# A change to a kernel

A Trainium2 kernel in Tile. Each change is traced through the code before it is run; then its result is given, and at the end why.

## The inputs

From the reference program:

~~~python
D_MODEL = 1024
BATCH = 1
SEQ = 512
DEPTH = 2
CHUNK = 128
A_HEADS = 4
A_HEAD_DIM = D_MODEL // 8
A_WIDTH = A_HEADS * A_HEAD_DIM
POOL_WINDOWS = (2, 4, 8, 16)
POOL_GROUPS = len(POOL_WINDOWS)
POOL_DIM = D_MODEL // 8
B_WIDTH = POOL_GROUPS * POOL_DIM
MIX_WIDTH = A_WIDTH + B_WIDTH
IN_WIDTH = 2 * A_WIDTH + B_WIDTH
CONV_DIM = D_MODEL
CONV_WIDTH = 31
FFN_DIM = ((8 * D_MODEL // 3 + 127) // 128) * 128
FFN_CONV_WIDTH = 3
DEEPNORM_ALPHA = (2 * DEPTH) ** 0.25
DEEPNORM_BETA = (8 * DEPTH) ** -0.25
ADA_INIT = 0.5
LN_EPS = 1e-5
N_EVEN = (DEPTH + 1) // 2
N_ODD = DEPTH // 2
_first_inputs = first_inputs
_narrow_inputs = first_inputs
GRID_W = 64
CTX_LEN = 256
HEAD_DIM = 64
MIX_WIDTH_2 = D_MODEL
A_HEADS_2 = MIX_WIDTH_2 // (2 * HEAD_DIM)
A_WIDTH_2 = A_HEADS_2 * HEAD_DIM
DECAY_LORA = 64
ICLR_LORA = 64
GATE_LORA = 128
B_HEADS = MIX_WIDTH_2 // (2 * HEAD_DIM)
B_KV_HEADS = 2
WINDOW = 128
BLOCK = 128
C_HEADS = MIX_WIDTH_2 // (2 * HEAD_DIM)
NA_KH = 8
def setup_inputs(seed=0):
    out = dict(first_inputs(seed))
    for name, value in second_inputs(seed + 1).items():
        if name != "x":
            out[name + "_2"] = value
    return out
def setup_inputs(seed=0):
    import zlib
    import numpy as np
    out = dict(_drawn_inputs(seed))
    spreads = {}
    factors = {'g_post_mix_2': 2.832,
     'g_post_ff_2': 2.887,
     'a_w2_2': 8.0,
     'a_a0_2': 5.018,
     'a_gn_w_2': 4.969,
     'a_gn_b_2': 8.0,
     'b_sink_2': 8.0,
     'c_rpb_2': 5.148,
     'd_q_gain_2': 8.0,
     'd_k_gain_2': 8.0}
    for name, (base, spread) in spreads.items():
        noise = np.random.default_rng([zlib.crc32(name.encode()), seed]).standard_normal(out[name].shape)
        drawn = base * np.exp(spread * noise) if base else spread * noise
        out[name] = __import__('jax').numpy.asarray(drawn.astype(out[name].dtype))
    for name, factor in factors.items():
        out[name] = (out[name] * factor).astype(out[name].dtype)
    return out
~~~

## The kernel

This version passes the check below. Parts that the changes do not touch are left out, as marked.

~~~python
# ... lines 1 to 6 stand in the diff
from concourse import mybir
F32 = mybir.dt.float32
F32R = mybir.dt.float32r
I32 = mybir.dt.int32
BF16 = mybir.dt.bfloat16
AF = mybir.ActivationFunctionType
ALU = mybir.AluOpType
AX = mybir.AxisListType
PSUM = bass.MemoryType.PSUM
MUL, ADD, SUB = ALU.mult, ALU.add, ALU.subtract
D = 1024
KD = 8
S = 512
# ... lines 20 to 34 left out
DECAY = float(np.exp(-0.5))
class Consts:
    def __init__(self):
        self.parts, self.at, self.n = [], {}, 0
    def put(self, name, a):
        a = np.asarray(a, np.float32)
        self.at[name] = (self.n, a.shape[1])
        self.n += a.shape[1]
        self.parts.append(a)
    def array(self):
        return np.ascontiguousarray(np.concatenate(self.parts, 1))
def host_consts():
# ... lines 47 to 53 stand in the diff
    ic = np.ones((4, 2, 8), np.float32)
    for g, w in enumerate(WINDOWS):
        h = w // 2
        t = np.arange(S)
        c = (np.minimum(t + h, S) - np.maximum(t - h, 0)).astype(np.float32)
        ic[g, 0] = np.float32(1) / c[:8]
        ic[g, 1] = np.float32(1) / c[-8:]
    c1.put("ic", np.repeat(ic.reshape(1, 64), 128, 0))
    f = p % 64
    inv = (np.float32(ROPE_BASE) ** (-np.arange(16, dtype=np.float32) / np.float32(16))).astype(np.float32)
    t = np.arange(S)
    pos = np.where((f < 32)[:, None], t[None] // GRID_W, t[None] % GRID_W).astype(np.float32)
    ang = (pos * inv[f % 16][:, None]).astype(np.float32).astype(np.float64)
    c3.put("cos", np.cos(ang))
    c3.put("sin", np.sin(ang))
    perm = np.zeros((128, 128))
# ... lines 70 to 74 left out
    c3.put("perm", perm)
    q, k = np.arange(128)[:, None], np.arange(128)[None]
    c2.put("prev", np.where(k >= q, 0, NEG))
    c2.put("next", np.where(k <= q, 0, NEG))
    t, u = (p % 64)[:, None], np.arange(64)[None]
    c4.put("eye", t == u)
    c4.put("mn0", u < t)
    c4.put("mn1", u > t)
    c4.put("mq0", t <= u)
    c4.put("mq1", t >= u)
    c4.put("dg", t // 16 == u // 16)
    c4.put("lo", np.concatenate([(t // 16 > u // 16) & (p[:, None] // 64 == q) for q in range(2)], 1))
    c4.put("dg2", p[:, None] // 16 == p[None] // 16)
    c6.put("reset", np.repeat(np.arange(T2)[None] % 64 != 0, 128, 0))
    c6.put("heads", p[:, None] // 64 == p[None] // 64)
    t = p % 64
    c5.put("colmask", np.where((np.arange(64)[None] >= np.clip(t - 8, 0, 48)[:, None])
                               & (np.arange(64)[None] < np.clip(t - 8, 0, 48)[:, None] + 16), 0, NEG))
    return [c0, c1, c2, c3, c4, c5, c6]
def bcast(ap, n):
    return bass.AP(tensor=ap.tensor, offset=ap.offset, ap=[[0, n]] + [list(d) for d in ap.ap])
class Kernel:
    WB, WT = (5, 5, 2), ("whi", "wlo", "wraw")
    ntmp = 6
    nhid = 8
    todo = []
# ... lines 101 to 103 left out
    ngate = ((2, 2), (1, 1))
    def __init__(self, tc, ap, consts):
# ... lines 106 to 109 left out
        self.wp = self.pool("wp")
        self.small = self.pool("small")
        self.nacc = self.pool("nacc")
        self.vp2 = self.pool("vec2")
        self.hp = self.pool("hT")
        self.vec, self.c = {}, {}
# ... lines 116 to 123 left out
    def cols(self, group, names, pool=None):
        nc = self.nc
        rows = []
        for name, v in names:
            f = v
            nd = len(v.shape)
# ... lines 130 to 132 left out
            rows.append((name, f.rearrange("(r c) -> r c", c=128), f.shape[0] // 128))
        total = sum(r[2] for r in rows)
        out = (pool or self.vp).tile([128, total], F32, name=f"vec_{group}")
# ... lines 136 to 138 left out
        for name, f, r in rows:
            self.vec[name] = out[:, pos:pos + r]
            a = 0
            while a < r:
                m = min(r - a, 128 - (pos + a) % 128)
                flat.append((pos + a, f[a:a + m, :], m))
                a += m
            pos += r
        while done < total:
            m = min(128, total - done)
            raw = self.wp.tile([128, 128], F32, tag="vraw", name=f"vr_{group}{done}", bufs=2)
            for q, f, k in flat:
                if done <= q < done + m:
                    nc.sync.dma_start(raw[q - done:q - done + k, :], f)
            t = self.ps.tile([128, 128], F32, tag="tr", name=f"vt_{group}{done}", bufs=2)
# ... lines 154 to 204 stand in the diff
        nc.tensor.transpose(t[:KD * m], c.rearrange("p m n -> p (m n)"), self.c["ident"])
        rows = self.wp.tile([128, 128], F32, tag="vraw", name="gater", bufs=2)
        nc.scalar.copy(rows[:KD * m], t[:KD * m])
        nc.sync.dma_start(dst.rearrange("m (r c) -> (m r) c", c=128), rows[:KD * m])
# ... lines 209 to 224 stand in the diff
                    nc.vector.tensor_scalar(m[:, x, k], m[:, x, k], 1.0, None, op0=ADD)
            yield m
    def fill(self):
        if self.todo:
            self.todo.pop(0)()
    def split(self, hi, lo, src, eng=None):
        nc = self.nc
        (nc.scalar.copy if eng is None else eng.tensor_copy)(hi, src)
        nc.vector.tensor_tensor(lo, src, hi, SUB)
    def weights(self, src, shape, name, scale=None, eng=None):
        nc = self.nc
        tile = lambda i, dt: self.wp.tile(shape, dt, tag=self.WT[i], name=f"{self.WT[i]}_{name}", bufs=self.WB[i])
        raw = tile(2, F32)
        nc.sync.dma_start(raw, src)
        if scale is not None:
            (eng or nc.vector).tensor_tensor(raw, raw, scale, MUL)
        hi, lo = tile(0, F32R), tile(1, F32R)
        nc.scalar.copy(hi, raw)
        (eng or nc.vector).tensor_tensor(lo, raw, hi, SUB)
        return hi, lo
    def w_up(self, w, c0, name, eng=None):
        return self.weights(w[:, c0:c0 + 128].rearrange("(k p) c -> p k c", p=128), [128, KD, 128], name, None, eng)
    def w_down(self, w, r0, c0, name, gate=None, eng=None):
        return self.weights(w[r0:r0 + 256, c0:c0 + 512].rearrange("(k p) c -> p k c", p=128), [128, 2, 512], name,
                            None if gate is None else gate[:, None, c0:c0 + 512].to_broadcast([128, 2, 512]), eng)
# ... lines 250 to 257 left out
    def up(self, out, w, hT, t0, n):
# ... lines 259 to 261 left out
        for a in range(0, n, m):
            for k in range(KD):
                self.mm3(out[:, a:a + m], (w[0][:, k, :], w[1][:, k, :]),
                         self.cols_of(hT, k, t0 + a, m), k == 0, k == KD - 1)
    def mm(self, out, a, b, **k):
        return self.nc.tensor.matmul(out, a, b, **k)
    def tr(self, out, x):
        return self.nc.tensor.transpose(out, x, self.c["ident"])
    def to_hT(self, hT, n, nt, t0, G, B, ks=range(KD)):
        nc = self.nc
        self.nhalf = 4
        for a in range(0, nt, 2):
            for k in ks:
                p = self.ps.tile([128, 256], F32, tag="tr", name="hTps", bufs=2)
                for t in range(2):
                    nc.tensor.transpose(p[:, 128 * t:128 * t + 128], n[:, a + t, 128 * k:128 * k + 128], self.c["ident"])
# ... lines 278 to 312 left out
        nc.scalar.activation(a, a, AF.Identity, bias=mv[:, 2:3], scale=mv[:, 1:2])
# ... lines 314 to 333 left out
    def down(self, w, src, acc, first, done=None, nt=NT, gate=None, x=None, eng=None):
        nc = self.nc
        n = len(src)
        piece = lambda half: [self.w_down(w, src[2 * i][2], 512 * half, "dn", gate, eng) for i in range(n // 2)]
        def part(t, half, ws):
            p = self.ps.tile([128, 512], F32, tag=self.dn[0], name="dnps", bufs=self.dn[1])
            for i, e in enumerate(src):
                wt = ws[i // 2]
                hi, lo, c = (*e[0:2], 128 * t) if t < NT or len(e) == 3 else (*e[3:5], 128 * (t - NT))
                self.mm3(p, (hi[:, c:c + 128], lo[:, c:c + 128]),
                         (wt[0][:, i % 2, :], wt[1][:, i % 2, :]), i == 0, i == n - 1)
            c = slice(512 * half, 512 * half + 512)
            if not first:
                nc.vector.tensor_tensor(acc[:, t, c], p, acc[:, t, c], ADD)
            elif x is None:
                nc.scalar.copy(acc[:, t, c], p)
            else:
                nc.vector.scalar_tensor_tensor(acc[:, t, c], x[:, t, c], ALPHA, p, op0=MUL, op1=ADD)
# ... lines 352 to 367 left out
    def tmp(self, name, n=S, dt=F32):
        return self.act.tile([128, n], dt, tag="tmp", name=name, bufs=self.ntmp)
    def mmps(self, name):
        return self.ps.tile([128, 512], F32, tag="mm", name=name, bufs=4)
# ... lines 372 to 377 left out
        acc = self.acc = self.new_acc()
# ... lines 379 to 402 left out
    def mixer0(self, ws, hT, done, gate, x):
# ... lines 404 to 421 left out
        wsp = self.ps.tile([128, 512], F32, tag="tr", name="wsps", bufs=2)
        for h in range(4):
            nc.tensor.transpose(wsp[:, 128 * h:128 * h + 128], wsr[:, 128 * h:128 * h + 128], self.c["ident"])
        wsT = self.tmp("wsT")
        nc.vector.tensor_copy(wsT, wsp)
        rs = self.ps.tile([128, 512], F32, tag="tr", name="rsps", bufs=2)
        nc.tensor.matmul(rs, self.c["ones"], wsT, start=True, stop=True)
        R = bsr
# ... lines 430 to 440 left out
            m = self.ps.tile([128, NT, 128], F32, tag="tr", name="mixps", bufs=2)
# ... lines 442 to 490 left out
        acc = self.new_acc()
# ... lines 492 to 494 left out
    def mixer1(self, hT, done, gate, x):
# ... lines 496 to 498 left out
        H = 15
# ... lines 500 to 513 left out
        def convs(*groups):
            for group in groups:
                todo = [(f, [k for k in [H] * (f not in taps_pe) + [k for k in range(31) if k != H] + [H] * (f in taps_pe)
# ... lines 517 to 531 left out
        def rounded(f):
# ... lines 533 to 538 left out
            wf = dw.rearrange("p (k f) -> p f k", f=KD)[:, f, :]
# ... lines 540 to 544 left out
        def conv_pe(f, zh, zl, wh, wl):
            p = self.mmps("cvacc")
            taps = taps_pe[f]
            for k in taps:
                dg = [self.act.tile([128, 128], F32R, tag=f"dg{x}", name="dg", bufs=3) for x in range(2)]
                nc.scalar.activation(dg[0], self.c["ident"], AF.Copy, scale=wh.bitcast(F32)[:, k:k + 1])
                nc.scalar.activation(dg[1], self.c["ident"], AF.Copy, scale=wl[:, k:k + 1])
                self.mm3(p, dg, (zh[:, k:k + S], zl[:, k:k + S]), k == taps[0], k == taps[-1])
            nc.scalar.activation(zc[f], p, AF.Identity, bias=db[:, f:f + 1])
# ... lines 554 to 556 left out
        for j, f in enumerate(order):
            gated(f)
            if f in taps_pe:
                parts.append((f, *rounded(f)))
            for _ in range(14 if j else 0):
                next(taps)
            if j >= 6:
                conv_pe(*parts.pop(0))
                for _ in range(12 if j == 6 else 24):
                    next(taps, None)
        ztok = self.new_acc()
        st = self.vp.tile([128, NT, 4, 6], F32, name="cvst")
        def to_tokens(pair):
            ps = []
            for t in range(0, NT, 2):
                p = self.mmps("cvt")
                for u in range(2):
                    for i, f in enumerate(pair):
                        nc.tensor.transpose(p[:, 256 * u + 128 * i:256 * u + 128 * i + 128], zc[f][:, 128 * (t + u):128 * (t + u) + 128],
                                            self.c["ident"])
                ps.append((t, p))
            return pair, ps
        def stats(j, pair, ps):
            for t, p in ps:
                for u in range(2):
                    nc.vector.bn_stats(st[:, t + u, j, :], p[:, 256 * u:256 * u + 256])
                zt = ztok.rearrange("p t (f c) -> p t f c", c=128)[:, t:t + 2, pair[0]:pair[1] + 1:pair[1] - pair[0]]
                nc.scalar.copy(zt, p.rearrange("p (t f c) -> p t f c", t=2, f=2))
        conv_pe(*parts.pop(0))
        assert not self.todo
# ... lines 587 to 593 stand in the diff
        var = self.vp.tile([128, NT], F32, name="cvvar")
        nc.vector.tensor_copy(var, mv[:, :, 1])
        self.rsqrt(var, var, LN_EPS)
        nc.vector.scalar_tensor_tensor(mv[:, :, 2], mv[:, :, 0], -1.0, var, op0=MUL, op1=MUL)
        for t in range(NT):
# ... lines 599 to 601 left out
            else:
                nc.scalar.activation(a, a, AF.Identity, bias=mv[:, t, 2:3], scale=var[:, t:t + 1])
        src = [self.hid(f) + (128 * f,) for f in range(KD)]
        for a in range(0, NT, 2):
            for f in range(KD):
                p = self.ps.tile([128, 256], F32, tag="tr", name="cvb", bufs=2)
                for t in range(2):
                    nc.tensor.transpose(p[:, 128 * t:128 * t + 128], ztok[:, a + t, 128 * f:128 * f + 128], self.c["ident"])
                o = self.tmp("cvs", 256)
                nc.scalar.activation(o, p, AF.Silu, bias=self.vec["cv_lnb"][:, f:f + 1], scale=self.vec["cv_lng"][:, f:f + 1])
                c = slice(128 * a, 128 * a + 256)
                self.split(src[f][0][:, c], src[f][1][:, c], o, nc.vector)
        acc = self.new_acc()
        with self.tc.issue_after(last.ins):
            self.down(w_out, src[:4], acc, True, gate=gate, x=x)
        self.down(w_out, src[4:], acc, False, done, gate=gate)
        return acc
    def block1(self, xd):
        nc, ap = self.nc, self.ap
        es = ExitStack()
        self.act = self.pool("act1", es)
# ... lines 623 to 640 stand in the diff
        for q in range(2):
            m0 = next(first)
            if q == 0:
                nc.sync.dma_start(x, ap["x"][0].rearrange("(t p) c -> p t c", p=128))
            self.to_hT(hT, x, NT, 0, m0[:, 1], m0[:, 0], range(4 * q, 4 * q + 4))
            ws += [self.w_down(ap["ab_w_in"][0], 256 * i, 512, "inv") for i in (2 * q, 2 * q + 1)]
        self.cols("b", [("sgu_g", ap["ab_sgu_ln_g"]), ("sgu_b", ap["ab_sgu_ln_b"]), ("pool_scale", ap["ab_pool_scale"])]
                  + [(f"ffn_b{i}", ap["ffn_ada_b"][i]) for i in range(2)]
                  + [(f"mix_lg{i}", ap["mix_ln_g"][i]) for i in range(2)]
                  + [(f"mix_lb{i}", ap["mix_ln_b"][i]) for i in range(2)])
        n = x
# ... lines 652 to 659 stand in the diff
            self.cols("d", [(n, ap[a][i]) for i in range(2) for n, a in ((f"ffn_dw{i}", "ffn_dw"), (f"ffn_db{i}", "ffn_dw_b"))])
# ... lines 661 to 669 stand in the diff
                self.to_hT(hT, n, NT, 0, *GB)
                self.new_x(x, n, *rows)
            rows = self.rows_gb(ap[f"{part}_ln_g"][i], ap[f"{part}_ln_b"][i])
# ... lines 673 to 684 stand in the diff
                self.ln(t, acc)
                if k == 3:
                    a = acc[:, t, :]
                    nc.vector.tensor_tensor(x[:, t, :], a, rows[0], MUL)
                    nc.vector.tensor_tensor(x[:, t, :], x[:, t, :], rows[1], ADD)
                    nc.sync.dma_start(xd[t], x[:, t, :])
                    self.rms(a, x[:, t, :])
            f = (lambda *a: self.ffn1(i, *a)) if part == "ffn" else (partial(self.mixer0, ws), self.mixer1)[i]
            n = f(hT, done, gate, x)
            assert not self.todo
        es.close()
        return n
    def rms_stats(self, src, junk):
        mv = self.small.tile([128, 3], F32, tag="mv", name="mv", bufs=4)
        self.nc.scalar.activation(junk, src, AF.Square, accum_out=mv[:, 0:1])
        self.rsqrt(mv[:, 1:2], mv[:, 0:1], RMS_EPS, 1.0 / D)
# ... lines 701 to 703 left out
    def post2(self, t, acc, gg, src, dst, norm):
        nc = self.nc
        a = acc[:, t, :]
        x = self.act.tile([128, D], F32, tag="xt", name="xt", bufs=self.nxt)
        nc.sync.dma_start(x, src)
        junk = self.act.tile([128, D], F32, tag="junk", name="junk", bufs=1)
        ag = self.act.tile([128, D], F32, tag="ag", name="ag", bufs=1)
        nc.gpsimd.tensor_tensor(ag, a, gg[:, 0 if t < NT else 1, :], MUL)
        r = self.rms_stats(a, junk)
        nc.vector.scalar_tensor_tensor(x, ag, r, x, op0=MUL, op1=ADD)
        nc.sync.dma_start(dst, x)
        if norm:
            self.rms(a, x)
    def gates2(self, i, chunk):
        m = self.ngate[i][chunk // 3]
        gg = self.act.tile([128, m, D], F32, tag="gg", name="gg")
        for j in range(m):
            self.nc.sync.dma_start(gg[:, j], bcast(self.rows2[i, chunk // 3, j], 128))
        return gg
    def put_gates2(self, i):
# ... lines 724 to 734 stand in the diff
        out = []
        for j in range(2):
            G = self.small.tile([128, KD], F32, tag="G2", name="G2", bufs=4)
            self.nc.vector.scalar_tensor_tensor(G, scale[:, j], 1.0, g, op0=ADD, op1=MUL)
            out.append((G, shift[:, j]))
        return out
    def hT2(self, n, mods, nt=NT2, first=False):
        hT = self.hT
        parts = [lambda: self.to_hT(hT, n[:, 0:NT, :], NT, 0, *mods[0])]
        if nt > NT:
            parts.insert(0 if first else 1, lambda: self.to_hT(hT, n[:, NT:nt, :], nt - NT, S, *mods[1]))
# ... lines 746 to 748 left out
    def hT_tile(self):
        return self.new_hT() + tuple(self.hc.tile([128, KD, T2 - S], F32R, tag=t, name=t) for t in ("hTchi", "hTclo"))
    def up2(self, w, hT, nt, t0=0):
        out = []
        for a, n in ((0, S), (S, 128 * nt - S)):
            if n and a >= t0:
                p = self.mmps("up2ps")[:, :n]
                self.up(p, w, hT, a, n)
                out.append((p, a, n))
        return out
    def ffn2(self, i, hT, nt, done):
        nc, ap = self.nc, self.ap
        acc = self.new_acc()
# ... lines 762 to 764 left out
        for g, per in enumerate(groups):
            src = []
            for _ in range(per):
                w = self.w_up(ap["w_ff1_2"][i], 128 * j, "ff1")
                h = self.tmp("ffh", T)
# ... lines 770 to 774 left out
                src.append((hi, lo, 128 * j))
# ... lines 776 to 779 left out
    def rope(self, x, ps):
# ... lines 781 to 783 left out
        t = self.tmp("rope")
# ... lines 785 to 787 left out
    def attention(self, active, qs, keys, vals, out, store, masks=(), **k):
# ... lines 789 to 795 left out
        pieces = [blocks[i:i + 4] for i in range(0, 2 * nb, 4)]
# ... lines 797 to 838 left out
        active.append([[partial(f, i) for i in range(n)] for f, n in ((scores, 2), (transposed, len(pieces)), (weighted, 1))])
# ... lines 840 to 853 left out
    def softmax(self, sc, sums, es, bias=None, nsink=None, sink=None, scale=None):
# ... lines 855 to 866 left out
        nc.scalar.activation(P, sc, AF.Exp, bias=nm, accum_out=sums, scale=1.0 if scale is None else scale)
# ... lines 868 to 870 left out
    def store_split(self, x, dst, key=False):
# ... lines 872 to 888 left out
            p = self.ps.tile([128, 512], F32, tag="tr", name="vtp", bufs=2)
            for n in range(nn):
                nc.tensor.transpose(p[:, 128 * n:128 * n + 128], x[:, 128 * (a + n):128 * (a + n) + 128], self.c["ident"])
            nc.scalar.copy(t[:, a:a + nn, :].rearrange("p n c -> p (n c)"), p[:, :128 * nn])
        nc.sync.dma_start(dst, t)
    def even(self, hT):
        nc, ap, V = self.nc, self.ap, self.vec
        vec = nc.vector
# ... lines 897 to 906 left out
        rows = self.nacc.tile([128, NT2 * D], F32, tag="nacc", name="rows").rearrange("p (x i t) -> p x i t", x=4, i=2)
        put = lambda dst, t: nc.sync.dma_start(dst.rearrange("n p t -> p n t"), t.rearrange("p (n t) -> p n t", n=NT2))
# ... lines 909 to 915 left out
        low, lw, part = {}, {}, {}
        def low_weights(*names):
            raw = self.wp.tile([128, D], F32, tag="wraw", name="lraw", bufs=self.WB[2])[:, :512 * len(names)]
# ... lines 919 to 925 left out
        def low_up(x, f, i, rows=slice(0, 128)):
# ... lines 927 to 945 left out
        def shifted(f, ps, x):
            c0, mp, mn = (V[k][:, f:f + 1] for k in ("mu_0", "mu_prev", "mu_next"))
# ... lines 948 to 963 left out
        def gate(i, ps):
# ... lines 965 to 1065 left out
        H = [job(f, heads, f) for f in (19, 20, 15, 16, 17, 18)]
# ... lines 1067 to 1089 left out
        n2 = self.ps.tile([128, 12], F32, tag="tr", name="n2", bufs=2)
# ... lines 1091 to 1098 left out
            p = self.ps.tile([128, 512], F32, tag="tr", name="kkb", bufs=2)
            for n in range(nn):
                nc.tensor.transpose(p[:, 128 * n:128 * n + 128], out[:, 128 * (a + n):128 * (a + n) + 128], self.c["ident"])
            sl = slice(128 * a, 128 * (a + nn))
            nc.vector.scalar_tensor_tensor(out[:, sl], k[:, sl], k_k, p[:, :128 * nn], op0=MUL, op1=MUL)
    def windowed(self, st, R):
# ... lines 1105 to 1110 left out
        raw = wt(2, [128, cc.n], F32, "consts2")
        nc.sync.dma_start(raw, self.ap["consts2"])
        mb = R.tile([128, 3, 128], BF16, name="maskb")
        nc.gpsimd.tensor_copy(mb[:, 0, :], self.c["ident"])
# ... lines 1115 to 1120 left out
        def load():
# ... lines 1122 to 1128 left out
            qs = wt(1, [128, 2, 128], F32R, "qs")
            nc.sync.dma_start(qs.bitcast(F32), st["qs"][i][:, :, 128 * t:128 * t + 128])
            loaded.append((keys, qs))
        for _ in range(3):
# ... lines 1133 to 1158 left out
    def recurrence(self, st, R):
        nc, ap, V = self.nc, self.ap, self.vec
        c = self.c
        mm = self.mm
        vec = nc.vector
        t2 = lambda name, tag="t2", bufs=6: R.tile([128, 512], F32, tag=tag, name=name, bufs=bufs)
        AB = self.nacc.tile([128, 3, 2048], F32, tag="nacc", name="AB")
        AB = [AB[:, j] for j in range(3)] + [self.hc.tile([128, 2048], F32, tag="hTclo", name="AB")]
# ... lines 1167 to 1181 left out
        def inverse_of(d, s):
            n = order[d][s]
            X = AB[(2 * s + d) % 4]
# ... lines 1185 to 1237 left out
        def blocks(s, E):
            B = R.tile([128, 16, 16], F32, tag="blk", name="B")
            nc.sync.dma_start(B, bin_[s % 3].rearrange("p (a b) -> p a b", a=16))
            X = R.tile([128, 2, 16, 16], F32, tag="blx", name="X")
# ... lines 1242 to 1256 left out
        def operators(d, E):
            Xd, Aw, QB, AD = (E[x] for x in ("Xd", "Aw", "QB", "AD"))
            X, XT, Y = v8(bufs["X"]), v8(bufs["XT"][d]), v8(bufs["Y"][d])
# ... lines 1260 to 1336 left out
            py = pa("py") if n % 3 else self.ps.tile([128, 512], F32, tag="z", name="py")
# ... lines 1338 to 1353 left out
        W = [self.wp.tile([128, 1024], F32, tag=t, name="big", bufs=n) for t, n in zip(self.WT, self.WB) for _ in range(n)]
# ... lines 1355 to 1359 left out
        bufs = dict(Aw=at(10, 12, 2, 5), QB=at(11, 13, 7, 6), AD=at(16, 17, 18, 19, 4, 9, 22, 23), X=W[0], XT=at(15, 1), Y=at(14, 8), MM=at(20, 3))
# ... lines 1361 to 1380 left out
    def odd(self, hT, M):
        nc, ap, V = self.nc, self.ap, self.vec
# ... lines 1383 to 1395 left out
        ssq = self.ps.tile([128, 32], F32, tag="tr", name="ssq", bufs=2)
# ... lines 1397 to 1412 left out
        def dk(ps):
# ... lines 1414 to 1420 left out
            ssk = self.ps.tile([128, 12], F32, tag="tr", name="ssk", bufs=2)
# ... lines 1422 to 1426 left out
            nc.vector.tensor_copy(dks.rearrange("p (n c) -> p n c", c=64), rk[:, :, None].to_broadcast([128, 12, 64]))
            yield
            for a, nn in ((0, 4), (4, 2)):
                p = mps()
                for n in range(nn):
                    nc.tensor.matmul(p[:, 128 * n:128 * n + 128], dks[:, 128 * (a + n):128 * (a + n) + 128],
                                     self.c["ident"], start=True, stop=True)
# ... lines 1434 to 1437 left out
        def dvalues(ps):
            ts = []
            for p, a, n in ps:
                ts.append((self.tmp("dvt"), a, n))
                nc.scalar.copy(ts[-1][0][:, :n], p)
            yield
            for t_, a, n in ts:
                p2 = self.ps.tile([128, 512], F32, tag="tr", name="dvp", bufs=2)
                for t in range(n // 128):
                    nc.tensor.transpose(p2[:, 128 * t:128 * t + 128], t_[:, 128 * t:128 * t + 128], self.c["ident"])
                nc.vector.tensor_copy(dv[:, a:a + n], p2[:, :n])
        def cq(i, ps):
            (p, _, _), = ps
            x = self.tmp("cq")
# ... lines 1452 to 1454 left out
        def ck(i, ps):
            x = new("ck")
            for p, a, n in ps:
                nc.scalar.copy(x[:, a:a + n], p)
            yield
            self.store_split(x, (st["kh"][i], st["kl"][i]), True)
        ups = lambda c0, nt: lambda: self.up2(self.w_up(w_in, c0, "ino"), hT, nt)
        self.staggered([(ups(1536 + 128 * i, NT), partial(dq, i)) for i in range(4)]
                       + [(ups(2048, NT2), dk), (ups(2176, NT2), dvalues)]
                       + [(ups(128 * i, NT), partial(cq, i)) for i in range(4)]
                       + [(ups(512 + 128 * i, NT2), partial(ck, i)) for i in range(4)])
        ws = [self.w_down(w_in, 256 * i, 1024, "inv") for i in range(4)]
        for t in range(NT2):
            p = mps()
            for k in range(KD):
                wt = ws[k // 2]
                self.mm3(p, self.cols_of(hT, k, 128 * t, 128),
# ... lines 1472 to 1477 stand in the diff
        W = [self.tc.dram_tile([64, 15, 127], F32, name=f"rpbd{h}") for h in range(8)]
        z = self.act.tile([64, 127], F32, name="zrow")
        def start():
            self.load_consts(5, self.act)
            nc.vector.memset(z, 0.0)
        def wide(h):
            src = ap["c_rpb_2"][0, h]
            nc.sync.dma_start(W[h], z[:, None, :].to_broadcast([64, 15, 127]))
            nc.sync.dma_start(W[h][:, :, 48:79], bass.AP(tensor=src.tensor, offset=src.offset, ap=[[0, 64], [31, 15], [1, 31]]))
        def head(h):
            T = self.act.tile([128, 14, 64], F32, tag="rpb", name="rpb", bufs=2)
            for rr in range(2):
                nc.sync.dma_start(T[64 * rr:64 * rr + 64],
                                  bass.AP(tensor=W[h].tensor, offset=W[h].offset + (1 - rr) * 127 + 63,
                                          ap=[[15 * 127 - 1, 64], [127, 14], [1, 64]]))
            nc.gpsimd.tensor_tensor(T, T, self.c["colmask"][:, None, :].to_broadcast([128, 14, 64]), ADD)
            nc.sync.dma_start(self.rpb[:, h, :], T.rearrange("p a b -> p (a b)"))
        wait = lambda: None
        return [wait] * 4 + [start] + [partial(f, h) for h in range(8) for f in (wide, head)]
    def odd_attention(self, st):
        nc, R = self.nc, self.act
        active = []
        for br in range(2):
            for i in range(4):
# ... lines 1502 to 1506 left out
                qs = R.tile([128, 2, S], F32R, tag="qs", name="qs", bufs=2)
                nc.sync.dma_start(qs.bitcast(F32), st["q"][4 * br + i])
# ... lines 1509 to 1512 left out
                for t in range(NT):
                    keys, vals, k = [], [], {}
                    for p in range(2):
                        h = 2 * i + p
                        g = p if br == 0 else h // 4
                        keys.append([(kh[:, g, c], kl[:, g, c]) for c in (slice(0, S), slice(S, T2))])
                        if br == 0:
                            vals.append([st["cv"][:, n, 64 * h:64 * h + 64] for n in range(NT2)])
                        else:
                            vals.append([st["dv"][:, 128 * n + 64 * g:128 * n + 64 * g + 64] for n in range(NT2)])
                    if br == 0:
                        k["bias"] = [T[:, p].rearrange("p a b -> p (a b)")[:, 64 * (6 - 2 * t):64 * (14 - 2 * t)] for p in range(2)]
                    else:
                        k["scale"] = [st["rq"][:, 8 * t + h:8 * t + h + 1] for h in (2 * i, 2 * i + 1)]
                    self.attention(active, qs[:, :, 128 * t:128 * t + 128], keys, vals, x[:, 128 * t:128 * t + 128],
# ... lines 1528 to 1530 left out
    def begin2(self):
        nc, ap, V = self.nc, self.ap, self.vec
        def mu0():
            m0 = self.vp2.tile([128, 15], F32, name="mu0")
            nc.vector.tensor_tensor(m0, V["mu_prev"], V["mu_next"], ADD)
            nc.vector.tensor_scalar(m0, m0, -1.0, 1.0, op0=MUL, op1=ADD)
            V["mu_0"] = m0
        def mods():
            self.mods = self.mods2(0, 0, V["g_pre_mix0"])
        def context(t):
            x = self.wp.tile([128, D], F32, tag="wraw", name="ctx", bufs=self.WB[2])
            nc.sync.dma_start(x, ap["ctx_2"][0, 128 * t:128 * t + 128, :])
            self.rms(self.acc[:, NT + t, :], x)
        return [lambda: self.cols("a2", [(f"b_ada{i}", ap["b_ada_2"][i]) for i in range(2)]
# ... lines 1545 to 1551 stand in the diff
            a = self.tmp("mixin", 128 * nt) if done else acc[:, 3:].rearrange("p t c -> p (t c)")[:, 768 * j:768 * j + 128 * nt]
            self.nc.sync.dma_start(a, st["out"][part][j])
            k = 4 * part + j
            for c in (0, S)[:1 if nt == NT else 2]:
                self.split(*self.cols_of(self.hT, k, c, min(S, 128 * nt - c)), a[:, c:min(c + S, 128 * nt)])
            src.append((*self.cols_of(self.hT, k, 0, S), 128 * k, *self.cols_of(self.hT, k, S, T2 - S)))
        self.down(self.ap["w_out_2"][i], src, acc, done is None, done, nt)
    def block2(self, n, xd, out, stop=None, dbg=None):
# ... lines 1560 to 1563 left out
        V = self.vec
# ... lines 1565 to 1574 left out
        mods = self.mods
        xsrc = lambda t: ap["ctx_2"][0, 128 * (t - NT):128 * (t - NT) + 128, :] if t >= NT else xd[t]
        for i in range(2):
            nt = NT2 if i == 0 else NT
            esM = ExitStack()
            if i == 0:
# ... lines 1581 to 1585 left out
                hT = self.hT2(n, mods)
# ... lines 1587 to 1589 left out
                R = self.act = self.pool("R", es)
# ... lines 1591 to 1598 left out
                for _ in range(4):
# ... lines 1600 to 1620 left out
                self.ntmp, self.nxt = 2, 4
            else:
# ... lines 1623 to 1627 left out
                hT = self.hT2(n, mods)
                st = self.odd(hT, M)
                mods = self.mods2(i, 3, V[f"g_pre_ff{i}"])
                es.close()
                es = ExitStack()
                R = self.pool("R1", es)
# ... lines 1634 to 1646 left out
                self.ntmp, self.nxt = 2, 4
# ... lines 1648 to 1652 left out
            if i == 0:
                mods = self.mods2(i, 3, V[f"g_pre_ff{i}"])
# ... lines 1655 to 1658 left out
            es = ExitStack()
            gemm_pools(es, f"f{i}")
            self.ntmp, self.nxt = 2, 3
            self.nhid = 5 if i == 0 else 9
# ... lines 1663 to 1669 stand in the diff
            es.close()
        self.esP.close()
        es2.close()
def emit(tc, ap, out, consts):
    k = Kernel(tc, ap, consts)
    k.esP = ExitStack()
    xd = tc.dram_tile([NT2, 128, D], F32, name="xd")
# ... lines 1677 to 1679 left out
def kernel(**inputs):
    from concourse.bass_utils import run_bass_kernel_spmd
# ... lines 1682 to 1684 left out
    def put(name, a):
        a = np.ascontiguousarray(a)
        arrays[f"in_{name}_dram"] = a
        ap[name] = nc.dram_tensor(f"in_{name}_dram", a.shape, mybir.dt.from_np(a.dtype), kind="ExternalInput").ap()
    for name, a in inputs.items():
        put(name, a)
    for i, c in enumerate(consts):
        put(f"consts{i}", c.array())
    out = nc.dram_tensor("out_0_dram", (1, S, D), F32, kind="ExternalOutput").ap()
# ... lines 1694 to 1697 left out
~~~

## The check

Each version is built for the chip and then run in the instruction-level simulator with its race detector on. The run must end, and the outputs must be finite and agree with the reference within bounds. A version can fail by a data race, a semaphore race, a deadlock, NaN or inf, wrong values, a read of memory that it has not written, or a refusal by the build. The simulator fills memory that was never written with NaN and refuses most reads of bytes that still belong to an earlier tile. Tile gives a tile its slot at its first write; tiles of one tag take their slots in the order in which the code first writes them, while other ready work may be reordered; a deadlock over slots is found when the kernel is built.

## Change 1, to the kernel above

~~~diff
--- before.py
+++ after.py
@@ -1,6 +1,7 @@
 from contextlib import ExitStack, nullcontext
 import numpy as np
 from functools import partial
+from itertools import zip_longest
 import concourse.bacc as bacc
 import concourse.bass as bass
 import concourse.tile as tile
@@ -47,7 +48,7 @@
     c0, c1, c2, c3, c4, c5, c6 = (Consts() for _ in range(7))
     p = np.arange(128)
     c0.put("ident", np.eye(128))
-    c0.put("sel", np.stack([p % 32 == 0, p % 32 == 1], 1))
+    c0.put("one", np.ones((128, 1)))
     c0.put("ones5", np.ones((128, 128)))
     c0.put("head", np.stack([p < 64, p >= 64], 1))
     c1.put("ones", np.ones((128, 128)))
@@ -154,51 +155,47 @@
             nc.tensor.transpose(t[:, :m], raw[:m, :], self.c["ident"][:m, :m])
             nc.vector.tensor_copy(out[:, done:done + m], t[:, :m])
             done += m
-    def silu_cols(self, name, vecs, pool=None):
-        nc = self.nc
-        t = (pool or self.vp).tile([128, KD, 32], F32, name=name)
-        nc.vector.memset(t, 0.0)
+    def silu_cols(self, name, vecs):
+        t = self.vp2.tile([128, len(vecs), KD], F32, name=name)
         for m, v in enumerate(vecs):
-            nc.scalar.activation(t[:, :, m], v, AF.Silu)
+            self.nc.scalar.activation(t[:, m], v, AF.Silu)
         return t
-    def ada_part(self, w, sil, c0, bufs=None):
-        nc = self.nc
-        n = 512 if bufs else 256
-        acc = self.ps.tile([128, n], F32, tag="tr", name="adaps", bufs=2)
-        raw = []
-        for h in range(0, KD, 4):
-            raw.append(bufs.pop(0) if bufs else self.adap.tile([128, 4, 256], F32, tag="adaw", name="adaw", bufs=self.nadaw))
-            nc.sync.dma_start(raw[-1], w[128 * h:128 * h + 512, c0:c0 + n].rearrange("(k p) c -> p k c", p=128))
-        for h, r in zip(range(0, KD, 4), raw):
-            for k in range(4):
-                nc.tensor.matmul(acc[32 * k:32 * k + 32], sil[:, h + k, :], r[:, k, :], start=h == 0, stop=h > 0)
-        rows = self.wp.tile([128, n], F32, tag="adar", name="adarows", bufs=1)
-        nc.scalar.copy(rows, acc)
-        return rows
-    def ada_store(self, w, sil, c0, dst):
-        def piece(c):
-            rows = self.ada_part(w, sil, c)
-            for m in range(dst.shape[0]):
-                self.nc.sync.dma_start(dst[m, :, c:c + 256], rows[m::32, :])
-        return [partial(piece, c) for c in (c0, c0 + 256)]
+    def ada_rows(self, acc, raw, sil, m, h):
+        v = self.nc.vector
+        for k in range(4):
+            s = sil[:, m, h + k:h + k + 1]
+            if h + k == 0:
+                v.tensor_scalar(acc, raw[:, k, :], s, None, op0=MUL)
+            else:
+                v.scalar_tensor_tensor(acc, raw[:, k, :], s, acc, op0=MUL, op1=ADD)
+    def ada_sums(self, t, acc):
+        for j in range(t.shape[1]):
+            self.nc.tensor.matmul(t[:, j:j + 1], acc[:, 128 * j:128 * j + 128], self.c["one"], start=True, stop=True)
+    def ada_piece(self, w, sil, c0, dst, ms, buf, sums):
+        nc = self.nc
+        n = len(ms)
+        a = []
+        def part(h):
+            raw = buf()
+            nc.sync.dma_start(raw, w[128 * h:128 * h + 512, c0:c0 + 256].rearrange("(k p) c -> p k c", p=128))
+            if h == 0:
+                a.extend(sums(n))
+            for m, acc in zip(ms, a):
+                self.ada_rows(acc, raw, sil, m, h)
+            if h:
+                t = self.ps.tile([128, n, 2], F32, tag="tr", name="adaps", bufs=2)
+                for x, acc in enumerate(a):
+                    self.ada_sums(t[:, x], acc)
+                nc.vector.tensor_copy(dst[:, ms[0]:ms[0] + n, c0 // 128:c0 // 128 + 2], t)
+        return [partial(part, 0), partial(part, 4)]
     def ada_load(self, d, bias, pool):
-        nc = self.nc
-        m, _, n = d.shape
-        n //= 128
-        raw = self.wp.tile([128, 128], F32, tag="vraw", name="modr", bufs=2)
-        for j in range(m):
-            for x in range(4):
-                a = n * (4 * j + x)
-                nc.sync.dma_start(raw[a:a + n, :], d[j, x].rearrange("(r c) -> r c", c=128))
-        t = self.ps.tile([128, 128], F32, tag="tr", name="modt", bufs=2)
-        nc.tensor.transpose(t[:, :4 * n * m], raw[:4 * n * m], self.c["ident"][:4 * n * m, :4 * n * m])
+        _, m, n = d.shape
         c = pool.tile([128, m, n], F32, tag=f"mod{m}{n}", name="mod", bufs=2)
-        nc.vector.tensor_reduce(c, t[:, :4 * n * m].rearrange("p (j x c) -> p j c x", j=m, x=4), axis=AX.X, op=ADD)
-        nc.vector.tensor_tensor(c, c, bias[:, None, :].to_broadcast([128, m, n]), ADD)
+        self.nc.vector.tensor_tensor(c, d, bias[:, None, :].to_broadcast([128, m, n]), ADD)
         return c
     def ada_gate(self, d, bias, finish, dst):
         nc = self.nc
-        m = d.shape[0]
+        m = d.shape[1]
         c = self.ada_load(d, bias, self.small)
         finish(c)
         t = self.ps.tile([2 * KD, 128], F32, tag="tr", name="gatet", bufs=2)
@@ -209,16 +206,18 @@
     def ada_first(self, w, sil, bias):
         nc = self.nc
         big = self.nacc.tile([128, 3, 4, 512], F32, tag="nacc", name="adaw0")
-        bufs = [big[:, j] for j in range(3)]
         m = self.vp.tile([128, 2, KD], F32, name="m0")
+        i = 0
         for q in range(2):
             for x in range(2):
-                bufs.append(bufs[0])
-                bufs.append(bufs[1])
-                rows = self.ada_part(w, sil, D * x + 512 * q, bufs)
-                t = self.ps.tile([128, 4], F32, tag="tr", name="adat", bufs=2)
-                for j in range(4):
-                    nc.tensor.matmul(t[:, j:j + 1], rows[:, 128 * j:128 * j + 128], self.c["sel"][:, :1], start=True, stop=True)
+                acc = self.tmp("adacc0")
+                c0 = D * x + 512 * q
+                for h in (0, 4):
+                    raw, i = big[:, i % 3], i + 1
+                    nc.sync.dma_start(raw, w[128 * h:128 * h + 512, c0:c0 + 512].rearrange("(k p) c -> p k c", p=128))
+                    self.ada_rows(acc, raw, sil, 0, h)
+                t = self.ps.tile([128, 4], F32, tag="tr", name="adaps", bufs=2)
+                self.ada_sums(t, acc)
                 k = slice(4 * q, 4 * q + 4)
                 nc.vector.tensor_tensor(m[:, x, k], t, bias[:, KD * x + 4 * q:KD * x + 4 * q + 4], ADD)
                 if x == 1:
@@ -587,7 +586,7 @@
         last = [*taps][-1]
         for j, pair in enumerate(((0, 1), (2, 3), (5, 6), (4, 7))):
             stats(j, *to_tokens(pair))
-        nc.scalar.activation(self.vp.tile([128, 1], F32, name="table"), self.c["sel"][:, 0:1], AF.Silu)
+        nc.scalar.activation(self.vp.tile([128, 1], F32, name="table"), self.c["one"], AF.Silu)
         mv = self.vp.tile([128, NT, 3], F32, name="cvmv")
         for t in range(NT):
             nc.vector.bn_aggr(mv[:, t, 0:2], st[:, t])
@@ -623,18 +622,19 @@
         self.vp = self.pool("vec1", es)
         self.ps = self.pool("ps1", self.esP, space=PSUM)
         self.load_consts(1, self.vp)
-        self.adap, self.nadaw = self.act, 2
         hT = self.new_hT()
-        self.adap.tile([128, 4, 256], F32, tag="adaw", name="adaw", bufs=self.nadaw)
+        adaw = lambda: self.act.tile([128, 4, 256], F32, tag="adaw", name="adaw", bufs=2)
+        adaw()
         self.tmp("first", S + 16)
         x = self.act.tile([128, NT, D], F32, name="x")
         self.cols("a", [("c", ap["c"]), ("c2", ap["c_2"]), ("cc2", ap["c_ctx_2"])] + [(f"mix_b{i}", ap["mix_ada_b"][i]) for i in range(2)])
         sil = self.silu_cols("silc", [self.vec["c"]])
-        sil2 = self.silu_cols("sil2", [self.vec["c2"], self.vec["cc2"]])
-        ada1 = self.tc.dram_tile([4, 1, 4, 3 * D], F32, name="ada1")
+        self.sil2 = sil2 = self.silu_cols("sil2", [self.vec["c2"], self.vec["cc2"]])
+        sums = lambda n: [self.vp.tile([128, 256], F32, tag="adacc", name="adacc", bufs=2) for _ in range(n)]
+        ada1 = [self.vp.tile([128, 1, 3 * KD], F32, name=f"ada1_{k}") for k in range(4)]
         rows1 = self.tc.dram_tile([4, 1, D], F32, name="gates1")
         self.rows2 = self.tc.dram_tile([2, 2, 2, D], F32, name="gates2")
-        self.ada_d = self.tc.dram_tile([2, 2, 4, 6 * D], F32, name="ada2")
+        self.ada_d = [self.vp2.tile([128, 2, 6 * KD], F32, name=f"ada2_{i}") for i in range(2)]
         V = self.vec
         first = self.ada_first(ap["mix_ada_w"][0], sil, V["mix_b0"])
         ws = []
@@ -652,8 +652,9 @@
         phases = [(i, part) for i in range(2) for part in ("mix", "ffn")]
         def ada(k, *qs):
             i, part = phases[k]
-            return [f for q in qs for f in self.ada_store(ap[f"{part}_ada_w"][i], sil, 512 * q, ada1[k])]
-        ada2 = [f for j in range(24) for f in self.ada_store(ap["w_ada_2"][j // 12], sil2, 512 * (j % 12), self.ada_d[j // 12])]
+            pieces = [self.ada_piece(ap[f"{part}_ada_w"][i], sil, 512 * q + c, ada1[k], (0,), adaw, sums) for q in qs for c in (0, 256)]
+            return [lambda p=p: [f() for f in p] for p in pieces]
+        ada2 = [f for c in range(24) for f in self.ada_piece(ap["w_ada_2"][0], sil2, 256 * c, self.ada_d[0], (0, 1), adaw, sums)]
         def columns():
             self.cols("c", [(f"ffn_lg{i}", ap["ffn_ln_g"][i]) for i in range(2)]
                       + [(f"ffn_lb{i}", ap["ffn_ln_b"][i]) for i in range(2)])
@@ -661,9 +662,9 @@
             self.cols("e", [("cv_dw", ap["cv_dw"]), ("cv_db", ap["cv_dw_b"]), ("cv_lng", ap["cv_ln_g"]),
                             ("cv_lnb", ap["cv_ln_b"])])
         todo = [ada(0,4,5)+[columns]+ada(1,0,1)+["gate"]+ada(1,2,3)+["mod"],
-                ada(1, 4, 5) + ["gate"] + ada(2, 0, 1, 2, 3) + ["mod"] + ada(2, 4, 5) + ada(3, 0, 1, 2, 3, 4, 5) + ada2[:12],
-                ["gate"] + ["mod"] + ada2[12:24],
-                ["gate"] + ada2[24:] + self.begin2()]
+                ada(1, 4, 5) + ["gate"] + ada(2, 0, 1, 2, 3) + ["mod"] + ada(2, 4, 5) + ada(3, 0, 1, 2, 3, 4, 5) + ada2[:14],
+                ["gate", "mod"],
+                ["gate"] + ada2[14:] + self.begin2()]
         for k, (i, part) in enumerate(phases):
             if k:
                 hT = self.new_hT()
@@ -673,12 +674,12 @@
             gate = self.act.tile([128, D], F32, tag="gate", name="gate", bufs=1)
             GB = []
             def put_gate():
-                self.ada_gate(ada1[k][:, :, 2 * D:], V[f"{part}_b{i}"][:, 16:24],
+                self.ada_gate(ada1[k][:, :, 2 * KD:], V[f"{part}_b{i}"][:, 16:24],
                               lambda c: nc.vector.tensor_scalar(c, c, 1.0, None, op0=ADD), rows1[k])
                 nc.sync.dma_start(gate, bcast(rows1[k, 0], 128))
             def put_mod():
                 ni, npart = phases[k + 1]
-                m = self.ada_load(ada1[k + 1][:, :, :2 * D], V[f"{npart}_b{ni}"][:, :16], self.vp)
+                m = self.ada_load(ada1[k + 1][:, :, :2 * KD], V[f"{npart}_b{ni}"][:, :16], self.vp)
                 GB.extend(self.fold(V[f"{part}_lg{i}"], V[f"{part}_lb{i}"], m))
             self.todo = [dict(gate=put_gate, mod=put_mod).get(f, f) if isinstance(f, str) else f for f in todo[k]]
             def done(t, acc):
@@ -724,11 +725,11 @@
         for x, part in enumerate(("mix", "ff")):
             m, c = self.ngate[i][x], 3 * x + 2
             g = self.vec[f"g_post_{part}{i}"]
-            self.ada_gate(self.ada_d[i][:m, :, c * D:c * D + D], self.vec[f"b_ada{i}"][:, 8 * c:8 * c + 8],
+            self.ada_gate(self.ada_d[i][:, :m, 8 * c:8 * c + 8], self.vec[f"b_ada{i}"][:, 8 * c:8 * c + 8],
                           lambda t: self.nc.vector.tensor_tensor(t, t, g[:, None, :].to_broadcast([128, m, KD]), MUL),
                           self.rows2[i, x, :m])
     def mods2(self, i, chunk, g):
-        m = self.ada_load(self.ada_d[i][:, :, chunk * D:chunk * D + 2 * D], self.vec[f"b_ada{i}"][:, 8 * chunk:8 * chunk + 16],
+        m = self.ada_load(self.ada_d[i][:, :, 8 * chunk:8 * chunk + 16], self.vec[f"b_ada{i}"][:, 8 * chunk:8 * chunk + 16],
                           self.vp2)
         return self.mod_cols(m[:, :, 0:KD], m[:, :, KD:2 * KD], g)
     def mod_cols(self, shift, scale, g):
@@ -1472,6 +1473,18 @@
                          (wt[0][:, k % 2, :], wt[1][:, k % 2, :]), k == 0, k == KD - 1)
             nc.scalar.copy(cv[:, t, :], p)
         return dict(st, cv=cv, dv=dv, rq=rq)
+    def second_ada(self, other):
+        buf = lambda: self.act.tile([128, D], F32, tag="xt", name="adaw", bufs=self.nxt).rearrange("p (k c) -> p k c", k=4)
+        n = 0
+        def sums(m):
+            nonlocal n
+            n += 1
+            t = self.act.tile([128, D], F32, tag=("junk", "ag")[n % 2], name="adacc", bufs=1)
+            return [t[:, 256 * x:256 * x + 256] for x in range(m)]
+        todo = [f for c in range(24) for f in self.ada_piece(self.ap["w_ada_2"][1], self.sil2, 256 * c, self.ada_d[1],
+                                                             (0, 1) if c < 8 else (0,), buf, sums)] + [lambda: self.put_gates2(1)]
+        steps = [[f] for f in todo[:16]] + [todo[i:i + 3] for i in range(16, len(todo), 3)]
+        return [lambda s=s, o=o: [f() for f in s + o] for s, o in zip_longest(steps, [[f] for f in other], fillvalue=[])]
     def rpb_table(self):
         nc, ap = self.nc, self.ap
         self.rpb = self.tc.dram_tile([128, 8, 14 * 64], F32, name="rpbt")
@@ -1545,7 +1558,7 @@
                                   + [(f"{g}{i}", ap[f"{g}_2"][i]) for g in ("g_pre_mix", "g_pre_ff", "g_post_mix", "g_post_ff") for i in range(2)], self.vp2),
                 lambda: self.cols("b2", [(x, ap[f"a_{x}_2"][0]) for x in ("mu_prev", "mu_next", "w0", "a0", "k_k", "k_a",
                                                                           "r_k", "gn_w", "gn_b")], self.vp2),
-                mu0, mods, lambda: self.put_gates2(0), lambda: self.put_gates2(1), lambda: context(0), lambda: context(1)]
+                mu0, mods, lambda: self.put_gates2(0), lambda: context(0), lambda: context(1)]
     def mix_out(self, i, st, acc, part, nt, done=None):
         src = []
         for j in range(4):
@@ -1663,7 +1676,7 @@
             hT = self.hT2(acc, mods, nt)
             gg = self.gates2(i, 5)
             done = lambda t, acc: self.post2(t, acc, gg, xd[t], xd[t] if i == 0 else out[t], i == 0)
-            self.todo = self.rpb_table() if i == 0 else []
+            self.todo = self.second_ada(self.rpb_table()) if i == 0 else []
             n = self.ffn2(i, hT, nt, done)
             if i == 0:
                 mods = self.mods2(1, 0, V["g_pre_mix1"])
~~~

### Trace

1. Hunks in order.
 - Import of `zip_longest`.
 - Const `sel` (two columns) becomes `one` (one column of ones) in c0.
 - `silu_cols` now makes a `[128, len, 8]` tile in `vp2`. `ada_part`/`ada_store` are replaced by `ada_rows` (VectorE), `ada_sums` (TensorE) and `ada_piece`, with PSUM tag `tr`.
 - `ada_load`/`ada_gate` take SBUF column tiles instead of DRAM rows.
 - `ada_first` uses a tile of tag `tmp` and three slices of `big`.
 - The dummy `table` activation reads `one`.
 - block1 gets tags `adaw` and `adacc`, tiles `ada1_k`, and `ada2_i` `[128, 2, 48]` in `vp2`.
 - The `todo` lists are re-cut, and the slices in put_gate, put_mod, put_gates2 and mods2 change from elements to 128-column units.
 - `second_ada` is new: it computes layer 1's modulation during the ffn of layer 0 in block2, using tags `xt`, `junk`, `ag`.
 - begin2 loses `put_gates2(1)`.

2. Constant and arithmetic. `ada_rows` builds acc[p, c] = sum over k of w[128(h+k)+p, c] * sil[p, m, h+k]; the call with h=0, k=0 overwrites and the other seven add. `ada_sums` multiplies acc[:, 128j:128j+128] by `one` `[128, 1]`, so t[q, j] is the sum over p of acc[p, 128j+q], a full 1024-term dot product. The weight reads use `rearrange("(k p) c -> p k c", p=128)`, and sil column k holds elements 128k+p. The layout agrees.

3. PSUM. Do several `start=True` matmuls into one bank lose earlier columns? The Trainium skill's PSUM page says that `first_mm` clears written bits, not data, over the bank. Each column is a single complete matmul, so nothing later accumulates on a cleared column. Tile `[128, n, 2]` is at most 16 bytes per partition, within one bank, and VectorE reads it once as the only PSUM tensor input. This is legal.

4. `ada_first`. Trips: q=0,x=0 uses slices 0,1; q=0,x=1 uses 2,0; q=1,x=0 uses 1,2; q=1,x=1 uses 0,1. Is slice 0 rewritten before `ada_rows` finishes with it? All are views of one `nacc` tile, whose reads and rewriting DMA Tile tracks. The result t `[128, 4]` is added with a `[128, 4]` bias slice. The order holds.

5. block1 pieces. `ada(k, ...)` wraps both parts of a piece in one lambda with `p=p` bound, `ms=(0,)`. `ada1[k]` is `[128, 1, 24]`; q=0..5 with c in (0, 256) gives columns 0:2, 2:4, ..., 22:24, all written. put_gate reads 16:24 after q=4,5; put_mod reads 0:16 after q=0..3. For phase 3, todo[1] runs `ada(3, 0..5)` before todo[2]'s "mod" and todo[3]'s "gate". Every read has its writer earlier in the code.

6. `ada2` holds 48 parts for layer 0. `ada2[:14]` is seven whole pieces; the other 34 run in todo[3], before begin2's `mods` and `put_gates2(0)`. c runs to 23, so columns reach 46:48, with `ms=(0, 1)` for every c. `ada2_0` is fully written. `adacc` has 2 slots; a two-row piece takes both and frees them after its `ada_sums`, before the next piece's first write in code order. `adaw` has 2 slots for two parts. No slot cycle shows. Whether the fills in ffn1 empty lists of 44 and about 42 entries rests on left-out lines.

7. Space. Added in `vp2`: ada2 2 x 384 bytes plus sil tiles of 32 and 64 bytes. In `vp`: ada1 4 x 96 and adacc 2048. Removed: two `[128, 8, 32]` tiles of 1024 bytes each, and `adar` of 2048. The net growth is negative.

8. `second_ada` slots. `buf` takes an `xt` slot (3 in that phase), 1024 elements viewed as 4 x 256, matching the weight piece. `sums` alternates `junk` and `ag`; a piece's two halves use one tile, and the next piece uses the other. post2 uses the same tags and its tiles come later or are separately released, so each acquisition waits for finished accessors only. The step lists: 49 items give 16 singles and 11 triples, 27 steps, against 21 rpb items; `zip_longest` pads with []. Whether ffn2 runs 27 fills is in left-out lines.

9. Which bytes of `ada2_1` are written? `(0, 1) if c < 8 else (0,)` with destination `dst[:, ms[0]:ms[0] + n, c0 // 128:c0 // 128 + 2]`. c=0 writes rows 0,1 columns 0:2; c=7 writes rows 0,1 columns 14:16; c=8 writes row 0 only, columns 16:18; c=23 writes row 0 columns 46:48. Row 1, columns 16:48, gets no write. No memset follows the tile() call in the printed hunk, and the former `ada_d` was a DRAM tile.

10. Readers of `ada2_1`. put_gates2(1): `ngate[1]` is (1, 1), so `[:, :1, 16:24]` and `[:, :1, 40:48]`; both are written. `mods2(1, 0, ...)` reads `[:, :, 0:16]`, both rows written. In block2's i=1 branch, after `st = self.odd(hT, M)`, stands `mods = self.mods2(i, 3, V[f"g_pre_ff{i}"])`. That reads `self.ada_d[i][:, :, 8 * chunk:8 * chunk + 16]` with chunk 3, which is `[:, :, 24:40]` over both rows.

11. Does anything restrict that read to row 0? `ada_load` takes m=2 from `d.shape` and issues `tensor_tensor(c, d, bias..., ADD)` over all `[128, 2, 16]`. Then `mod_cols` loops `for j in range(2)`. Row 1's G2 is not used by hT2, since nt is NT for i=1, but the VectorE read itself takes place. Formerly both rows were computed for all 12 column blocks, so this read was covered.

12. Weighing: steps 2 to 8 show no earlier fault in the printed lines; the open points are fill counts. Step 10's read of 16 columns x 128 partitions of unwritten SBUF is certain on every schedule. It would yield NaN in `mod`, but the first failure is the read of never-written memory. Forecast: the build goes through and the simulator stops at `mods2(1, 3)`.

Verdict before the run: it reads memory that it has not written, or goes out of bounds (chance of passing: 6 in 100).

### Result

The version read memory that it had not written, or went out of bounds.

~~~text
RuntimeError: Attempt to read data for sbuf tensor ada2_1_116 (id: 20) accessed memory that's partially uninitialized
~~~

## Trying a fix

Steps 9 and 10 found it. The message's ada2_1 is `ada_d[1]`, and "partially uninitialized" fits `[:, :, 24:40]`, with row 0 written and row 1 not. The 116 and id 20 are the tool's own labels. Zeros in row 1, columns 16:48, suffice, since its results go unused.

~~~diff
--- before.py
+++ after.py
@@ -636,4 +636,5 @@
         self.rows2 = self.tc.dram_tile([2, 2, 2, D], F32, name="gates2")
         self.ada_d = [self.vp2.tile([128, 2, 6 * KD], F32, name=f"ada2_{i}") for i in range(2)]
+        nc.vector.memset(self.ada_d[1][:, 1, 2 * KD:], 0.0)
         V = self.vec
         first = self.ada_first(ap["mix_ada_w"][0], sil, V["mix_b0"])
~~~

The memset covers exactly row 1, columns 16:48, disjoint from every `ada_piece` write, so `mods2(1, 3)` reads finite bytes. Row 1 then yields an unused G2. No tile or space is added; only the first write of `ada2_1` moves into block1, in a pool that stays open. The build had already gone through, so slots and fill counts likely hold. What remains is a fault in layer 1's last part or in the output values. Chance of passing: 91 in 100.

The patched version passed the check.

The run confirms that zeros in row 1, columns 16:48, clear the refused read and that the outputs agree; the patched version was not run on a chip. The patch only quiets the check: `ada_load` and `mod_cols` still compute a row 1 that `hT2` skips at `nt` equal to NT. It gives up no part of the change, and adds one memset. Limiting `mods2` and `mod_cols` to row 0 for that call would remove the read instead.

## Why change 1 failed

The deciding rule, that a VectorE instruction may not read unwritten SBUF bytes even where the result is dropped, comes from the check and its message. Before the change, `ada_store` filled both rows of `ada_d[1]` for all columns, which protected this read.

Only the checker objects, by the code: the result of `mods2(1, 3)` goes to `self.hT2(acc, mods, nt)`, where `nt` is NT for i == 1, so that call skips `mods[1]`, and stale bytes on a chip would reach no output (not run). The earlier `self.hT2(n, mods)` of the same layer does use `mods[1]`, but its values come from `mods2(1, 0)`, whose columns 0:16 are written in both rows.

The trace in hindsight. Steps 9 and 10 decided it, and they hold.

Step 5 is false: it says of `ada1[k]`, for "q=0..5", "all written". For k = 0 only `ada(0,4,5)` runs, so `ada1[0]` gets columns 16:24 alone. That is harmless, since put_mod reads `ada1[k + 1]`.

The fill counts left open in steps 6 and 8 rested on left-out lines, and step 8's "come later or are separately released" was a guess about post2. The patched version keeps all of these lines and passed, so neither point was a fault that the check finds.

To carry over. When a change stops computing part of a buffer because the result is unused, check each reader's slice against the written rows and columns, including readers whose output for that part is later ignored.
